# Two-layer decoder with three attention mixers and a SwiGLU feed-forward

A Trainium2 kernel in Tile, and a series of changes to it. Each change is traced through the code, then its result is given.

The kernel runs two decoder layers over 512 tokens: each step list in `STEPS` builds values, queries and heads for the three mixers, then the output projection and a layer norm; a feed-forward of 22 blocks and a second layer norm follow. `prep_one` loads a weight chunk by DMA into a `raw` tile, and `split` turns it into a high and a low float32r part, for all but two `wva` chunks in the `whi` and `wlo` rings of five, which `mm3` multiplies in three matmuls. Matmuls accumulate in eight PSUM banks shared out by `PB` as three `acc`, one `pv`, two `s` and two `tp`; ScalarE and VectorE empty them into `res` or into SBUF tiles whose tags have the slot counts in `BUFS`. The 22 `swiglu` outputs of a layer all stand in the code before the down projection that uses them, so `ACTS` spreads them over tags that the attention part has finished with. Tile orders the work mainly through data dependencies and slots: a tile takes its slot at its first write and gives it back after its last use, read or write.

## The inputs

The reference program's inputs, by name, type and shape:

~~~text
x: float32 [1, 512, 1024]
rel_bias: float32 [32, 10]
w_in: float32 [2, 1024, 2336]
q_norm_g: float32 [2, 256]
kv_norm_g: float32 [2, 128]
w_uq: float32 [2, 256, 576]
w_ukv: float32 [2, 128, 768]
diff_lambda: float32 [2, 4, 32]
subln_g: float32 [2, 64]
w_o: float32 [2, 1024, 1024]
ln1_g: float32 [2, 1024]
ln1_b: float32 [2, 1024]
ln2_g: float32 [2, 1024]
ln2_b: float32 [2, 1024]
w_gate: float32 [2, 1024, 2816]
w_up: float32 [2, 1024, 2816]
w_down: float32 [2, 2816, 1024]
~~~

## The kernel

This version passes the check below.

~~~python
import math
from contextlib import ExitStack
from functools import partial
import concourse.bass as bass
import concourse.tile as tile
from concourse import mybir
from concourse._compat import with_exitstack
F32 = mybir.dt.float32
F32R = mybir.dt.float32r
AF = mybir.ActivationFunctionType
ALU = mybir.AluOpType
PSUM = bass.MemoryType.PSUM
P = 128
S = 512
D = 1024
L = 2
NTB = S // P
FF = 2816
NFF = FF // P
ALPHA = (2 * L) ** 0.25
LN_EPS = 1e-5
LATENT_EPS = 1e-6
SUBLN_EPS = 1e-5
A_SCALE = 0.125
B_SCALE = 32 ** -0.5
C_SCALE = 96 ** -0.5
NEG = -3.0e38
WARM = 2
CHUNKS = {"wva": 768, "wa": 1024, "wvb": 1024, "wb": 1024, "wc": 832, "wu": 768, "woa": 768, "wo": 1024,
          "wgu": 1024, "wd": 1024}
STEPS = [("VA QA0 AH0 QA1 QA2 AH1 AH2 AH3 AH4 AH5 QB0 VB QB1 BH0 BH1 CI BN0 W0 CT BH2 W1 BH3 CV W2 BN1 "
          "CH0 CH1 CH2 CH3 CH4 W3 W4 CH5 W5 WC").split(),
         ("VA QA0 QA1 AH0 QA2 AH1 QB0 AH2 AH3 AH4 VB AH5 BH0 BH1 QB1 BH2 CI BN0 W0 W1 BH3 W2 CT CV BN1 "
          "CH0 CH1 CH2 CH3 CH4 W3 CH5 W4 W5 WC").split()]
BUFS = {"x": 4, "hd": 10, "v": 4, "vb": 4, "qk": 13, "e1": 3, "e2": 2, "e3": 2, "e4": 2, "m": 4, "pt": 5, "pu": 2, "bias": 4,
        "sm": 35, "sc": 35, "sr": 8, "st": 37}
PB = {"acc": 3, "pv": 1, "s": 2, "tp": 2}
ACTS = "qk qk qk e4 bias qk bias qk qk m qk e4 bias qk hd qk qk hd qk m e4 qk".split()
ENG = {"wva": "g", "wa": "g", "wvb": "v", "wb": "g", "wc": "v", "wu": "g", "woa": "g", "wo": "g", "wgu0": "v",
       "wgu1": "v", "hA": "v", "hB": "g", "hC": "g", "qC": "g", "latq": "s", "latkv": "s"}
EARLY = 4
WCB = "acc acc acc acc pv acc acc pv".split()
CUTS = [[576, 512, 704, 960], [512, 896, 576, 1024]]
PRIO = {"AH2": 70, "QB0": -30, "AH4": -60, "QA2": -120, "W3": 1000, "QB1": -100, "BH1": 1160, "CH2": 270,
        "AH5": 130, "AH0": -60, "QA0": 30, "VB": -70, "BH2": 30, "W1": 100, "BN1": -460, "QA1": 30, "AH1": 30,
        "BH3": 40, "CH4": -130, "W2": 60, "W0": -130, "CV": -300}
BANKS = [tag for tag, n in PB.items() for _ in range(n)]
@with_exitstack
def hybrid_decoder(ctx: ExitStack, tc: tile.TileContext, I, out):
    nc = tc.nc
    v, sc, gp, pe = nc.vector, nc.scalar, nc.gpsimd, nc.tensor
    const = ctx.enter_context(tc.tile_pool(name="const", bufs=1))
    wp = ctx.enter_context(tc.tile_pool(name="wp", bufs=1))
    sb = ctx.enter_context(tc.tile_pool(name="sb", bufs=1))
    ps = ctx.enter_context(tc.tile_pool(name="ps", bufs=1, space=PSUM))
    cnt = [0]
    def on(key):
        return {"v": v, "g": gp, "s": sc}[ENG.get(key, "v")]
    def nm(s):
        cnt[0] += 1
        return f"{s}_{cnt[0]}"
    def T(tag, shape, dt=F32):
        return sb.tile(shape, dt, tag=tag, name=nm(tag), bufs=BUFS[tag])
    def bank(tag):
        return ps.tile([P, 512], F32, tag="ps_" + tag, name=nm("ps" + tag), bufs=PB[tag])
    ident = const.tile([P, P], F32, name="ident")
    res = const.tile([P, NTB, D], F32, name="res")
    rope = const.tile([P, NTB, 64], F32, name="rope")
    pair = const.tile([P, 2], F32, name="pair")
    small = const.tile([P, L, 4], F32, name="small")
    mhalf = const.tile([P, 8], F32, name="mhalf")
    neglam = const.tile([P, L], F32, name="neglam")
    subg = const.tile([P, L], F32, name="subg")
    def parts(steps, l):
        n = {"VA": [("wva", i) for i in range(4)], "VB": [("wvb", i) for i in range(2)],
             "CI": [("wc", i) for i in range(4)], "CV": [("wu", i) for i in range(3)],
             "WC": [("wo", i) for i in range(2, 5)]}
        n.update({f"QA{p}": [("wa", 2 * p), ("wa", 2 * p + 1)] for p in range(3)})
        n.update({f"QB{p}": [("wb", 2 * p), ("wb", 2 * p + 1)] for p in range(2)})
        n.update({f"W{c}": [("woa", c)] for c in range(4)})
        n.update({f"W{c}": [("wo", c - 4)] for c in range(4, 6)})
        return [(name, l, i) for step in steps for name, i in n.get(step, ())]
    order = []
    for l in range(L):
        order += parts(STEPS[l], l)
        order += [("wgu", l, i) for i in range(2 * NFF)]
        order += [("wd", l, i) for i in range(NFF)]
    place = {key: n for n, key in enumerate(order)}
    ready, loads = {}, {}
    state = {"prepped": 0}
    DEPTH = 5
    def prep_one():
        n = state["prepped"]
        if n >= len(order):
            return
        state["prepped"] += 1
        name, l, i = order[n]
        w = CHUNKS[name]
        raw = wp.tile([P, 1024], F32, tag="raw", name=nm("raw"), bufs=2)
        loads[name, l, i] = nc.sync.dma_start(raw[:, :w], I[name][l, i])
        if name == "wva" and i < 2:
            hi, lo = ([T("qk", [P, 384], F32R) for _ in range(2)] for _ in range(2))
            for a in range(2):
                split(hi[a], lo[a], raw[:, a * 384:(a + 1) * 384])
            ready[n] = (hi, lo)
            return
        hi = wp.tile([P, 1024], F32R, tag="whi", name=nm("whi"), bufs=DEPTH)
        lo = wp.tile([P, 1024], F32R, tag="wlo", name=nm("wlo"), bufs=DEPTH)
        eng = on(f"wgu{i // 4}" if name == "wgu" else name) if n >= 6 else v
        scale = small[:, l, i:i + 1] if name == "wu" else None
        if scale is not None and eng is gp:
            v.tensor_scalar(raw[:, :w], raw[:, :w], scale, None, op0=ALU.mult)
            scale = None
        split(hi[:, :w], lo[:, :w], raw[:, :w], scale, eng)
        ready[n] = (hi, lo)
    def prep_until(key):
        while state["prepped"] <= place[key]:
            prep_one()
        return place[key]
    def chunks(*keys):
        first = min(place[k] for k in keys)
        while state["prepped"] < min(first + DEPTH, len(order)):
            prep_one()
        return [ready[place[k]] for k in keys]
    def split(hi, lo, src, scale=None, eng=v):
        if scale is None:
            sc.activation(hi, src, AF.Copy)
            eng.tensor_tensor(lo, src, hi.bitcast(F32), op=ALU.subtract)
        else:
            sc.activation(hi, src, AF.Copy, scale=scale)
            v.scalar_tensor_tensor(lo, src, scale, hi.bitcast(F32), op0=ALU.mult, op1=ALU.subtract)
    def mm3(o, a, b, first, last):
        (ah, al), (bh, bl) = a, b
        pe.matmul(o, ah, bh, start=first, stop=False)
        pe.matmul(o, ah, bl, start=False, stop=False)
        pe.matmul(o, al, bh, start=False, stop=last)
    X = {}
    def xt(k, lo, hi):
        return tuple(X[s][k // 4][:, k % 4, lo:hi] for s in ("h", "l"))
    def new_x():
        X["h"] = [T("x", [P, 4, S], F32R) for _ in range(2)]
        X["l"] = [T("x", [P, 4, S], F32R) for _ in range(2)]
    def project(o, key, lo=0, hi=S):
        (wh, wl), = chunks(key)
        for k in range(8):
            w = (wh[:, k * P:(k + 1) * P], wl[:, k * P:(k + 1) * P])
            mm3(o, w, xt(k, lo, hi), k == 0, k == 7)
    zero = T("m", [P, S])
    v.memset(zero, 0.0)
    warm = bank("s")
    for _ in range(WARM):
        pe.matmul(warm, zero[:, :P], zero, start=True, stop=True)
    new_x()
    first_v = [bank(t) for t in ("tp", "tp", "pv", "s")]
    for k in range(8):
        raw = T("hd", [P, S])
        nc.sync.dma_start(raw, I["xT"][k])
        split(X["h"][k // 4][:, k % 4, :], X["l"][k // 4][:, k % 4, :], raw)
        raw = T("qk", [P, 384])
        last_load = nc.sync.dma_start(raw, I["wva"][0, k // 2, :, (k % 2) * 384:(k % 2) * 384 + 384])
        if k % 2 == 0:
            ring = [wp.tile([P, 1024], F32R, tag=t, name=nm(t), bufs=DEPTH) for t in ("whi", "wlo")]
        w = tuple(a[:, (k % 2) * 384:(k % 2) * 384 + 384] for a in ring)
        split(*w, raw)
        for tb in range(NTB):
            mm3(first_v[tb][:, :384], xt(k, tb * P, tb * P + P), w, k == 0, k == 7)
    state["prepped"] = 4
    prep_until(("wa", 0, 1))
    nc.sync.dma_start(ident, I["ident"])
    nc.sync.dma_start(small, I["small"])
    nc.sync.dma_start(rope, I["rope"])
    nc.sync.dma_start(pair, I["pair"])
    v.memset(mhalf, -0.5)
    for l in range(L):
        lam_init = 0.8 - 0.6 * math.exp(-0.3 * l)
        t = T("m", [P, 2, 32])
        dl = T("m", [P, 128])
        nc.sync.dma_start(dl, I["lam"][l])
        dl = dl.rearrange("p (a b c) -> p a b c", a=2, b=2)
        v.tensor_tensor(t, dl[:, :, 0, :], dl[:, :, 1, :], op=ALU.mult)
        e = T("st", [P, 2])
        v.reduce_sum(e, t, axis=mybir.AxisListType.X)
        e2 = T("st", [P, 2])
        sc.activation(e2, e, AF.Exp)
        e3 = T("st", [P, 1])
        v.tensor_tensor(e3, e2[:, 1:2], e2[:, 0:1], op=ALU.subtract)
        v.tensor_scalar(neglam[:, l:l + 1], e3, -lam_init, None, op0=ALU.add)
        v.tensor_scalar(subg[:, l:l + 1], small[:, l, 3:4], 1.0 - lam_init, None, op0=ALU.mult)
    def softmax_block(q, k, bias, i):
        w = (i + 1) * P
        s = bank("s")
        if isinstance(q, tuple):
            mm3(s[:, :w], tuple(a[:, i * P:(i + 1) * P] for a in q), tuple(a[:, :w] for a in k), True, True)
        else:
            for n, kn in enumerate(k):
                pe.matmul(s[:, :w], q[:, i * P:(i + 1) * P], kn[:, :w], start=n == 0, stop=n == len(k) - 1)
        e = T(f"e{i + 1}", [P, w])
        m, den, rden = (T("sm", [P, 1]) for _ in range(3))
        v.tensor_tensor_reduce(out=e, in0=s[:, :w], in1=bias[:, S - w:], op0=ALU.add, op1=ALU.min,
                               scale=-1.0, scalar=-NEG, accum_out=m)
        sc.activation(e, e, AF.Exp, bias=m, scale=-1.0, accum_out=den)
        v.reciprocal(rden, den)
        return e, rden
    def softmax_map(q, k, bias):
        es = []
        for i in range(NTB):
            e, rden = softmax_block(q, k, bias, i)
            gp.tensor_scalar(e, e, rden, 1.0, op0=ALU.mult, op1=ALU.mult)
            es.append(e)
        return es
    def transposed(es):
        at = {0: (0, 0), 1: (1, 0), 3: (1, 384), 2: (2, 0)}
        width = (512, 512, 256)
        banks = []
        for n in range(3):
            b = bank("tp")
            for j in range(NTB):
                if at[j][0] == n:
                    for i in range(j, NTB):
                        c = at[j][1] + (i - j) * P
                        pe.transpose(b[:, c:c + P], es[i][:, j * P:(j + 1) * P], ident)
            hi, lo = (T("pt" if n < 2 else "pu", [P, width[n]], F32R) for _ in range(2))
            split(hi, lo, b[:, :width[n]])
            banks.append((hi, lo))
        return [tuple(a[:, at[j][1]:at[j][1] + S - j * P] for a in banks[at[j][0]]) for j in range(NTB)]
    def value_tile(acc, n=6, tag="v"):
        t = T(tag, [P, n // 2, 256], F32R)
        src = acc[:, :64 * n].rearrange("p (a s d) -> p a s d", s=2, d=64)
        halves = t.rearrange("p a (s d) -> p a s d", d=64)
        split(halves[:, :, 0::3, :], halves[:, :, 1:3, :], src)
        return t
    def value_tiles(n, chunk, width, blocks=range(NTB)):
        per = 8 // len(chunk)
        vt = []
        for tb in blocks:
            acc = bank("acc")
            for k in range(8):
                w = tuple(a[k % per] if isinstance(a, list) else a[:, (k % per) * width:(k % per + 1) * width]
                          for a in chunk[k // per])
                mm3(acc[:, :width], xt(k, tb * P, tb * P + P), w, k == 0, k == 7)
            vt.append(value_tile(acc, n, "vb" if n == 4 else "v"))
        return vt
    def qk_tile(key, scale):
        acc = bank("acc")
        project(acc, key)
        hi, lo = (T("qk", [P, S], F32R) for _ in range(2))
        split(hi, lo, acc, scale)
        return hi, lo
    def load(src, tag="bias"):
        b = T(tag, [P, S])
        nc.sync.dma_start(b, src)
        return b
    def heads_out(o, eng=v):
        hi, lo = (T("hd", [P, S], F32R) for _ in range(2))
        split(hi, lo, o, eng=eng)
        return hi, lo
    def layer_norm(tb, total, g, b, cut=512):
        r = res[:, tb, :]
        mean, var, rstd, shift = (T("st", [P, 1]) for _ in range(4))
        v.tensor_scalar(mean, total[:, 0:1], total[:, 1:2], -1.0 / D, op0=ALU.add, op1=ALU.mult)
        square = T("st", [P, 1])
        sc.activation(T("e4", [P, D], mybir.dt.bfloat16), r, AF.Square, bias=mean, accum_out=square)
        v.tensor_scalar(var, square, 1.0 / D, LN_EPS, op0=ALU.mult, op1=ALU.add)
        gp.tensor_tensor(rstd, var, mhalf[:, 0:1], op=ALU.pow)
        v.tensor_tensor(shift, mean, rstd, op=ALU.mult)
        c = r[:, 512:]
        sc.activation(c, c, AF.Identity, bias=shift, scale=rstd)
        c = r[:, :512]
        v.scalar_tensor_tensor(c, c, mean, g[0], op0=ALU.add, op1=ALU.mult)
        v.scalar_tensor_tensor(c, c, rstd, b[0], op0=ALU.mult, op1=ALU.add)
        for eng, lo, hi in ((gp, cut, D), (v, 512, cut)):
            if lo < hi:
                c = r[:, lo:hi]
                eng.tensor_tensor(c, c, g[1][:, lo - 512:hi - 512], op=ALU.mult)
                eng.tensor_tensor(c, c, b[1][:, lo - 512:hi - 512], op=ALU.add)
    def last_norm(tb, stats, g, b):
        mv, var, rstd = T("st", [P, 2]), T("st", [P, 1]), T("st", [P, 1])
        v.bn_aggr(mv, stats)
        v.tensor_scalar(var, mv[:, 1:2], LN_EPS, None, op0=ALU.add)
        gp.tensor_tensor(rstd, var, mhalf[:, 0:1], op=ALU.pow)
        halves = [res[:, tb, h * 512:(h + 1) * 512] for h in range(2)]
        for h in range(2):
            v.scalar_tensor_tensor(halves[h], halves[h], mv[:, 0:1], g[h], op0=ALU.subtract, op1=ALU.mult)
        c = halves[1][:, 256:]
        sc.activation(c, c, AF.Copy, scale=rstd)
        gp.tensor_tensor(c, c, b[1][:, 256:], op=ALU.add)
        v.scalar_tensor_tensor(halves[0], halves[0], rstd, b[0], op0=ALU.mult, op1=ALU.add)
        c = halves[1][:, :256]
        v.scalar_tensor_tensor(c, c, rstd, b[1][:, :256], op0=ALU.mult, op1=ALU.add)
    def to_x(tb, tag):
        for h in range(2):
            b = bank(tag)
            for a in range(4):
                c = h * 4 + a
                pe.transpose(b[:, a * P:(a + 1) * P], res[:, tb, c * P:(c + 1) * P], ident)
            src = b.rearrange("p (a t) -> p a t", a=4)
            split(X["h"][h][:, :, tb * P:(tb + 1) * P], X["l"][h][:, :, tb * P:(tb + 1) * P], src)
    def load_ln(l, which, tag):
        got = []
        for what in ("g", "b"):
            t = I["ln"]
            for h in range(2):
                row = ((l * 2 + which) * 2 + (what == "b")) * D + h * 512
                got.append(load(bass.AP(tensor=t.tensor, offset=t.offset + row, ap=[[0, P], [1, 512]]), tag))
        return got[:2], got[2:]
    for l in range(L):
        heads, vt, qk, memo = {}, {}, {}, {}
        def residual(lo, hi, tb, acc, first, total=None):
            r = res[:, tb, lo:hi]
            v.scalar_tensor_tensor(r, r, ALPHA if first else 1.0, acc, op0=ALU.mult, op1=ALU.add, accum_out=total)
        def output_share(c):
            (wh, wl), = chunks(("woa", l, c) if c < 4 else ("wo", l, c - 4))
            ks, n, lo = (range(0, 3), 256, c * 256) if c < 4 else (range(3, 5), 512, (c - 4) * 512)
            for tb in range(NTB):
                acc = bank("acc")[:, :n]
                for a, k in enumerate(ks):
                    w = (wh[:, a * n:(a + 1) * n], wl[:, a * n:(a + 1) * n])
                    mm3(acc, tuple(t[:, tb * P:(tb + 1) * P] for t in heads[k]), w, a == 0, k == ks[-1])
                residual(lo, lo + n, tb, acc, c < 4)
        def output_rest():
            wo = chunks(*[("wo", l, c) for c in range(2, 5)])
            g1 = load_ln(l, 0, "qk")
            new_x()
            accs = {}
            def part(u, ns):
                tb, half = divmod(u, 2)
                if u not in accs:
                    accs[u] = bank(WCB[u])
                for n in ns:
                    mm3(accs[u], tuple(a[:, tb * P:(tb + 1) * P] for a in heads[5 + n]),
                        tuple(a[:, half * 512:(half + 1) * 512] for a in wo[n]), n == 0, n == 2)
            for u in range(EARLY):
                part(u, (0, 1))
            for tb in range(NTB):
                total = T("st", [P, 2])
                for half in range(2):
                    u = 2 * tb + half
                    part(u, (2,) if u < EARLY else range(3))
                    residual(half * 512, half * 512 + 512, tb, accs[u], False, total[:, half:half + 1])
                layer_norm(tb, total, *g1, cut=CUTS[0][tb])
                to_x(tb, "tp")
        def values_a():
            vt["A"] = [value_tile(b) for b in first_v] if l == 0 else next_v
        def values_b():
            vt["B"] = value_tiles(4, chunks(*[("wvb", l, i) for i in range(2)]), 256)
            if l == 0:
                with tc.issue_after(loads[order[state["prepped"] - 1]].ins):
                    nc.sync.dma_start(res, I["x"].rearrange("(t p) d -> p t d", p=P))
        def queries(mixer, p):
            name, scale = ("wa", A_SCALE) if mixer == "A" else ("wb", B_SCALE)
            q, k = qk_tile((name, l, 2 * p), scale), qk_tile((name, l, 2 * p + 1), None)
            n, heights, stacks = {"A": (2, 64, ((0, 1), (0, 1), (1, 0))),
                                  "B": (4, 32, ((0, 1, 0, 1), (0, 0, 1, 1)))}[mixer]
            for m in range(n - 1, -1, -1):
                tiles = [T("qk", [P, S], F32R) for _ in stacks]
                for i, (t, which) in enumerate(zip(tiles, stacks)):
                    for g, w in enumerate(which):
                        nc.sync.dma_start(t[heights * g:heights * (g + 1)].bitcast(F32),
                                          (k if i else q)[w][heights * m:heights * (m + 1)].bitcast(F32))
                qk[mixer, p, m] = tiles
        def weighted(mixer, h, pT):
            p, s = h // 2, h % 2
            acc = bank("pv")
            for j in range(NTB):
                va = vt[mixer][j][:, p, 128 * s:128 * s + 128]
                for n, part in enumerate(pT[j]):
                    pe.matmul(acc[:, j * P:], va, part, start=j + n == 0, stop=j + n == NTB)
            if s:
                memo[mixer, p] = T("hd", [P, S])
            o = memo[mixer, p]
            mine, other = slice(64 * s, 64 * s + 64), slice(64 - 64 * s, 128 - 64 * s)
            sc.activation(o[mine], acc[other], AF.Copy)
            v.tensor_tensor(o[mine], o[mine], acc[mine], op=ALU.add)
            return o
        def head_a(h):
            p, s = h // 2, h % 2
            if h == 1:
                memo["lnc"] = load(I["lnc"], "m")
            q, *k = qk["A", p, s]
            b = load(I["bias"][h])
            gp.tensor_tensor(b, b, memo["lnc"], op=ALU.add)
            es = softmax_map(q, k, b)
            o = weighted("A", h, transposed(es))
            if s == 0:
                heads[p] = heads_out(o, on("hA"))
        def head_b(h):
            p, s = h // 2, h % 2
            b = load(I["bias"][6 + h])
            es = []
            for i in range(NTB):
                (q1, *k1), (q2, *k2) = qk["B", p, 2 * s], qk["B", p, 2 * s + 1]
                e, r1 = softmax_block(q1, k1, b, i)
                e2, r2 = softmax_block(q2, k2, b, i)
                gp.tensor_scalar(e2, e2, r2, neglam[:, l:l + 1], op0=ALU.mult, op1=ALU.mult)
                v.scalar_tensor_tensor(e, e, r1, e2, op0=ALU.mult, op1=ALU.add)
                es.append(e)
            weighted("B", h, transposed(es))
        def norm_b(p):
            o, sq = memo["B", p], T("hd", [P, S])
            sc.activation(sq, o, AF.Square)
            ss = bank("pv")
            for i in range(NTB):
                pe.matmul(ss[:, 2 * i:2 * i + 2], sq[:, i * P:(i + 1) * P], pair, start=True, stop=True)
            ms, rstd = T("st", [P, 8]), T("st", [P, 8])
            v.tensor_scalar(ms, ss[:, 0:8], 1.0 / 64.0, SUBLN_EPS, op0=ALU.mult, op1=ALU.add)
            gp.tensor_tensor(rstd, ms, mhalf, op=ALU.pow)
            wide = T("hd", [P, S])
            v.tensor_copy(wide.rearrange("p (a d) -> p a d", d=64), rstd.unsqueeze(2).to_broadcast([P, 8, 64]))
            b = bank("pv")
            for i in range(NTB):
                pe.transpose(b[:, i * P:(i + 1) * P], wide[:, i * P:(i + 1) * P], ident)
            v.scalar_tensor_tensor(o, o, subg[:, l:l + 1], b, op0=ALU.mult, op1=ALU.mult)
            heads[3 + p] = heads_out(o, on("hB"))
        def latents():
            wc = chunks(*[("wc", l, i) for i in range(4)])
            memo["c"] = []
            for tb in range(NTB):
                acc = bank("acc")
                for k in range(8):
                    w = tuple(a[:, (k % 2) * 416:(k % 2) * 416 + 416] for a in wc[k // 2])
                    mm3(acc[:, :416], xt(k, tb * P, tb * P + P), w, k == 0, k == 7)
                junk, c = T("m", [P, 384]), T("m", [P, 512])
                ss, ep, rstd = (T("sc", [P, 2]) for _ in range(3))
                for n, (lo, hi) in enumerate(((0, 256), (256, 384))):
                    sc.activation(junk[:, lo:hi], acc[:, lo:hi], AF.Square, accum_out=ss[:, n:n + 1])
                    v.tensor_scalar(ep[:, n:n + 1], ss[:, n:n + 1], 1.0 / (hi - lo), LATENT_EPS,
                                    op0=ALU.mult, op1=ALU.add)
                gp.tensor_tensor(rstd, ep, mhalf[:, 0:2], op=ALU.pow)
                for n, (lo, hi) in enumerate(((0, 256), (256, 384))):
                    if on(("latq", "latkv")[n]) is sc:
                        sc.activation(c[:, lo:hi], acc[:, lo:hi], AF.Copy, scale=rstd[:, n:n + 1])
                    else:
                        v.tensor_scalar(c[:, lo:hi], acc[:, lo:hi], rstd[:, n:n + 1], None, op0=ALU.mult)
                t1, t2 = T("sr", [P, 32]), T("sr", [P, 32])
                v.tensor_tensor(t1, acc[:, 384:416], rope[:, tb, 0:32], op=ALU.mult)
                v.tensor_tensor(t2[:, 0:16], acc[:, 400:416], rope[:, tb, 32:48], op=ALU.mult)
                v.tensor_tensor(t2[:, 16:32], acc[:, 384:400], rope[:, tb, 48:64], op=ALU.mult)
                for r in range(4):
                    gp.tensor_tensor(c[:, 384 + 32 * r:416 + 32 * r], t1, t2, op=ALU.add)
                memo["c"].append(c)
        def latents_t():
            cT = [T("x", [P, 4, S], F32R) for _ in range(2)]
            for tb, c in enumerate(memo["c"]):
                b = bank("acc")
                for a in range(4):
                    pe.transpose(b[:, a * P:(a + 1) * P], c[:, a * P:(a + 1) * P], ident)
                split(*(t[:, :, tb * P:(tb + 1) * P] for t in cT), b.rearrange("p (a t) -> p a t", a=4))
            memo["cT"] = cT
        def values_c():
            memo["wu"] = chunks(*[("wu", l, i) for i in range(3)])
            memo["mask"] = load(I["cmask"])
            memo["cs"] = [load(I["cs"][:, s, :]) for s in range(2)]
            vt["C"] = []
            for tb in range(NTB):
                acc = bank("acc")
                mm3(acc[:, :384], tuple(a[:, 2, tb * P:tb * P + P] for a in memo["cT"]),
                    tuple(a[:, 384:768] for a in memo["wu"][2]), True, True)
                vt["C"].append(value_tile(acc))
        def head_c(h):
            p, s = h // 2, h % 2
            cT, wu = memo["cT"], memo["wu"]
            if s:
                memo["kn"] = bank("acc")
                mm3(memo["kn"], tuple(a[:, p * P:(p + 1) * P] for a in wu[2]), tuple(a[:, 2, :] for a in cT),
                    True, True)
            n, r = slice(64 * s, 64 * s + 64), slice(64 - 64 * s, 128 - 64 * s)
            if p == 0:
                memo["k", s] = tuple(T("qk", [P, S], F32R) for _ in range(2))
                for a, k in enumerate(memo["k", s]):
                    gp.tensor_scalar(k[r], cT[a][r, 3, :], 1.0, 1.0, op0=ALU.mult, op1=ALU.mult)
            k = memo["k", s]
            split(k[0][n], k[1][n], memo["kn"][n])
            qp = bank("acc")
            for a in range(2):
                mm3(qp, tuple(t[:, h * P:(h + 1) * P] for t in wu[a]), tuple(t[:, a, :] for t in cT), a == 0, a == 1)
            qf = T("m", [P, S])
            v.tensor_tensor(qf, qp, memo["cs"][s], op=ALU.mult)
            q = tuple(T("qk", [P, S], F32R) for _ in range(2))
            split(*q, qf, eng=on("qC"))
            if h == 4:
                last_head(q, k)
                return
            es = softmax_map(q, k, memo["mask"])
            o = weighted("C", h, transposed(es))
            if h == 5:
                heads[7] = tuple(T("hd", [P, S], F32R) for _ in range(2))
                split(*(a[64:] for a in heads[7]), o[64:], eng=gp)
            elif s == 0:
                heads[5 + p] = heads_out(o, on("hC"))
        def last_head(q, k):
            acc, o = bank("pv"), memo["C", 2]
            for i in range(NTB):
                e, rden = softmax_block(q, k, memo["mask"], i)
                gp.tensor_scalar(e, e, rden, 1.0, op0=ALU.mult, op1=ALU.mult)
                w, t = (i + 1) * P, slice(i * P, (i + 1) * P)
                b = bank("tp")
                for j in range(i + 1):
                    pe.transpose(b[:, j * P:(j + 1) * P], e[:, j * P:(j + 1) * P], ident)
                parts = tuple(T("pt", [P, w], F32R) for _ in range(2))
                split(*parts, b[:, :w])
                for j in range(i + 1):
                    for n, part in enumerate(parts):
                        pe.matmul(acc[:, t], vt["C"][j][:, 2, :128], part[:, j * P:(j + 1) * P],
                                  start=j + n == 0, stop=j + n == i + 1)
                sc.activation(o[:64, t], acc[64:, t], AF.Copy)
                v.tensor_tensor(o[:64, t], o[:64, t], acc[:64, t], op=ALU.add)
                split(*(a[:64, t] for a in heads[7]), o[:64, t])
        steps = {"VA": values_a, "VB": values_b, "CI": latents, "CT": latents_t, "CV": values_c, "WC": output_rest}
        steps.update({f"QA{p}": partial(queries, "A", p) for p in range(3)})
        steps.update({f"QB{p}": partial(queries, "B", p) for p in range(2)})
        steps.update({f"AH{h}": partial(head_a, h ^ 1) for h in range(6)})
        steps.update({f"BH{h}": partial(head_b, h ^ 1) for h in range(4)})
        steps.update({f"CH{h}": partial(head_c, h ^ 1) for h in range(6)})
        steps.update({f"BN{p}": partial(norm_b, p) for p in range(2)})
        steps.update({f"W{c}": partial(output_share, c) for c in range(6)})
        for step in STEPS[l]:
            tc.cur_priority -= PRIO.get(step, 0)
            steps[step]()
            tc.cur_priority += PRIO.get(step, 0)
        act = []
        tags = ACTS
        def swiglu(m, gps, ups):
            s = T("m", [P, S])
            sc.activation(s, gps, AF.Silu)
            a = T(tags[m], [P, S])
            v.tensor_tensor(a, ups, s, op=ALU.mult)
            act.append(a)
        first = [bank(t) for t in BANKS[:4]]
        for lo in (0, 256):
            for n in range(4):
                project(first[n][:, lo:lo + 256], ("wgu", l, n), lo, lo + 256)
        for m in range(2):
            swiglu(m, first[2 * m], first[2 * m + 1])
        for m in range(2, NFF):
            gps, ups = bank("acc"), bank("acc")
            project(gps, ("wgu", l, 2 * m))
            project(ups, ("wgu", l, 2 * m + 1))
            swiglu(m, gps, ups)
        LAST = 3 if l + 1 < L else 5
        banks = [bank(t) for t in BANKS]
        def act_split(k):
            hi, lo = (T("hd", [P, S], F32R) for _ in range(2))
            split(hi, lo, act[k])
            return hi, lo
        def down(k, a, w, tb, half, first, last):
            mm3(banks[2 * tb + half], tuple(x[:, tb * P:(tb + 1) * P] for x in a),
                tuple(x[:, half * 512:(half + 1) * 512] for x in w), first, last)
        for k in range(NFF - LAST):
            w, = chunks(("wd", l, k))
            a = act_split(k)
            for tb in range(NTB):
                for half in range(2):
                    down(k, a, w, tb, half, k == 0, False)
        ks = range(NFF - LAST, NFF)
        ws = chunks(*[("wd", l, k) for k in ks])
        acts = [act_split(k) for k in ks]
        g2 = load_ln(l, 1, "pt")
        if l + 1 < L:
            wva = [ready[prep_until(("wva", l + 1, i))] for i in range(4)]
            next_v = []
        for tb in range(NTB):
            total = T("st", [P, 2])
            final = l + 1 == L and tb == NTB - 1
            stats = T("st", [P, 2, 6]) if final else None
            for half in range(2):
                for n, k in enumerate(ks):
                    down(k, acts[n], ws[n], tb, half, False, n == LAST - 1)
                r = res[:, tb, half * 512:(half + 1) * 512]
                v.scalar_tensor_tensor(r, r, ALPHA, banks[2 * tb + half], op0=ALU.mult, op1=ALU.add,
                                       accum_out=total[:, half:half + 1])
                if final:
                    v.bn_stats(stats[:, half, :], r)
            if final:
                last_norm(tb, stats, *g2)
            else:
                layer_norm(tb, total, *g2, cut=CUTS[1][tb])
            if l + 1 < L:
                if tb == 0:
                    new_x()
                to_x(tb, "acc")
                next_v += value_tiles(6, wva, 384, [tb])
            else:
                for half in range(2):
                    c = slice(half * 512, (half + 1) * 512)
                    nc.sync.dma_start(out[tb * P:(tb + 1) * P, c], res[:, tb, c])
def _bucket(dist):
    import numpy as np
    d = np.maximum(dist, 0)
    df = np.maximum(d, 1).astype(np.float32)
    large = 16 + (np.log(df / np.float32(16)) / np.float32(math.log(128.0)) * np.float32(16)).astype(np.int32)
    return np.where(d < 16, d, np.minimum(large, 31))
def _layout(inp):
    import numpy as np
    f = {k: np.asarray(a) for k, a in inp.items()}
    out = {}
    x = f["x"].reshape(S, D)
    out["x"] = x
    out["xT"] = x.T.reshape(8, P, S)
    def cols(w, width):
        n = w.shape[2] // width
        return w.reshape(L, w.shape[1] // P, P, n, width).transpose(0, 3, 2, 1, 4).reshape(L, n, P, -1)
    def ksplit(w, n):
        return w.reshape(L, n, -1, P, w.shape[2]).transpose(0, 1, 3, 2, 4).reshape(L, n, P, -1)
    w_in = f["w_in"]
    qa = cols(w_in[:, :, 0:384], P)
    ka = cols(w_in[:, :, 384:768], P)
    out["wa"] = np.stack([qa, ka], 2).reshape(L, 6, P, 1024)
    out["wva"] = ksplit(w_in[:, :, 768:1152], 4)
    qb = cols(w_in[:, :, 1152:1408], P)
    kb = cols(w_in[:, :, 1408:1664], P)
    out["wb"] = np.stack([qb, kb], 2).reshape(L, 4, P, 1024)
    out["wvb"] = ksplit(w_in[:, :, 1664:1920], 2)
    out["wc"] = ksplit(w_in[:, :, 1920:2336], 4)
    uq = f["w_uq"].reshape(L, 256, 6, 96)
    nope, r1, r2 = uq[..., :64], uq[..., 64:80], uq[..., 80:96]
    even = np.concatenate([nope, r1, r2, r2, r1], -1)
    odd = np.concatenate([r1, r2, r2, r1, nope], -1)
    heads = [even[:, :, h] if h % 2 == 0 else odd[:, :, h] for h in range(6)]
    uq = np.concatenate(heads, -1).reshape(L, 2, P, 768)
    ukv = f["w_ukv"].reshape(L, P, 6, 128)
    ukv = np.concatenate([ukv[..., :64].reshape(L, P, 384), ukv[..., 64:].reshape(L, P, 384)], -1)
    out["wu"] = np.concatenate([uq, ukv[:, None]], 1)
    wo = f["w_o"].reshape(L, 8, P, D)
    out["woa"] = wo[:, :3].reshape(L, 3, P, 4, 256).transpose(0, 3, 2, 1, 4).reshape(L, 4, P, 768)
    wob = wo[:, 3:5].reshape(L, 2, P, 2, 512).transpose(0, 3, 2, 1, 4).reshape(L, 2, P, D)
    out["wo"] = np.concatenate([wob, wo[:, 5:]], 1)
    out["wgu"] = np.stack([cols(f["w_gate"], P), cols(f["w_up"], P)], 2).reshape(L, 2 * NFF, P, 1024)
    out["wd"] = f["w_down"].reshape(L, NFF, P, D)
    out["ln"] = np.stack([np.stack([f["ln1_g"], f["ln1_b"]], 1), np.stack([f["ln2_g"], f["ln2_b"]], 1)], 1)
    small = np.empty((P, L, 4), f["x"].dtype)
    for l in range(L):
        small[:, l, 0:2] = f["q_norm_g"][l].reshape(2, P).T
        small[:, l, 2] = f["kv_norm_g"][l]
        small[:, l, 3] = np.tile(f["subln_g"][l], 2)
    out["small"] = small
    out["lam"] = np.broadcast_to(f["diff_lambda"].reshape(L, 1, 128), (L, P, 128))
    dist = np.arange(P)[:, None] + 384 - np.arange(S)[None, :]
    count = (dist <= 128).astype(np.int32) + (dist % 4 == 0) + (dist % 16 == 0)
    count = np.where(dist >= 0, count, 0)
    table = f["rel_bias"][_bucket(dist)]
    bias = np.empty((10, P, S), table.dtype)
    for h in range(10):
        keep = count > 0 if h < 6 else dist >= 0
        bias[h] = np.where(keep, table[:, :, h], np.float32(NEG))
    out["bias"] = bias
    out["lnc"] = np.log(np.maximum(count, 1)).astype(np.float32)
    out["cmask"] = np.where(dist >= 0, 0.0, NEG).astype(np.float32)
    inv = np.float32(10000.0) ** (-np.arange(16, dtype=np.float32) / np.float32(16))
    ang = (np.arange(S, dtype=np.float32)[:, None] * inv[None, :]).astype(np.float64)
    cos, sin = np.cos(ang), np.sin(ang)
    rope = np.concatenate([cos, cos, -sin, sin], 1).astype(np.float32)
    out["rope"] = rope.reshape(NTB, P, 64).transpose(1, 0, 2)
    rot = np.concatenate([cos, cos, -sin, sin], 1).T * C_SCALE
    flat = np.full((64, S), C_SCALE)
    out["cs"] = np.stack([np.concatenate([flat, rot]), np.concatenate([rot, flat])], 1).astype(np.float32)
    out["ident"] = np.eye(P, dtype=np.float32)
    out["pair"] = np.kron(np.eye(2), np.ones((64, 1))).astype(np.float32)
    return {k: np.ascontiguousarray(a) for k, a in out.items()}
def kernel(**inputs):
    import concourse.bacc as _bacc
    from concourse.bass_utils import run_bass_kernel_spmd as _run
    arrays = {f"in_{k}": a for k, a in _layout(inputs).items()}
    nc = _bacc.Bacc("TRN2", target_bir_lowering=False, num_devices=1)
    aps = {k[3:]: nc.dram_tensor(k, a.shape, mybir.dt.from_np(a.dtype), kind="ExternalInput").ap()
           for k, a in arrays.items()}
    out = nc.dram_tensor("out_0", (S, D), F32, kind="ExternalOutput").ap()
    with tile.TileContext(nc, schedule_with_timeline_sim=True) as tc:
        hybrid_decoder(tc, aps, out)
    r = _run(nc, [arrays], core_ids=[0])
    return r.results[0]["out_0"].reshape(1, S, D)
~~~

## The check

Each version is built for the chip and then run in the instruction-level simulator with its race detector on. The run must end, and the outputs must be finite and agree with the reference within bounds. A version can fail by a data race (a PSUM bank conflict among them), a semaphore race, a deadlock, NaN or inf, wrong values, a read of memory that it has not written, or a refusal by the build. The simulator fills memory that was never written with NaN and refuses most reads of bytes that still belong to an earlier tile. Tile gives a tile its slot at its first write; tiles of one tag take their slots in the order in which the code first writes them, while other ready work may be reordered; a deadlock over slots is found when the kernel is built.

## Change 1, to the kernel above

This one passes the check and is taken as given; a later change starts from it.

~~~diff
--- before.py
+++ after.py
@@ -287,7 +287,7 @@
         v.scalar_tensor_tensor(halves[0], halves[0], rstd, b[0], op0=ALU.mult, op1=ALU.add)
         c = halves[1][:, :256]
         v.scalar_tensor_tensor(c, c, rstd, b[1][:, :256], op0=ALU.mult, op1=ALU.add)
-    def to_x(tb, tag):
+    def to_x(tb, tag, also=None):
         for h in range(2):
             b = bank(tag)
             for a in range(4):
~~~

## Change 2, to the kernel above

~~~diff
--- before.py
+++ after.py
@@ -52,6 +52,9 @@
     const = ctx.enter_context(tc.tile_pool(name="const", bufs=1))
     wp = ctx.enter_context(tc.tile_pool(name="wp", bufs=1))
     sb = ctx.enter_context(tc.tile_pool(name="sb", bufs=1))
+    now = {}
+    OF_A = ("hd", "v", "vb", "qk", "e1", "e2", "e3", "m", "pt", "pu", "bias", "sm", "sc", "sr")
+    FB = {"a": 22, "fm": 4, "fh": 10, "ln": 4, "wv": 8}
     ps = ctx.enter_context(tc.tile_pool(name="ps", bufs=1, space=PSUM))
     cnt = [0]
     def on(key):
@@ -60,7 +63,14 @@
         cnt[0] += 1
         return f"{s}_{cnt[0]}"
     def T(tag, shape, dt=F32):
-        return sb.tile(shape, dt, tag=tag, name=nm(tag), bufs=BUFS[tag])
+        if tag in FB:
+            return now["F"].tile(shape, dt, tag=tag, name=nm(tag), bufs=FB[tag])
+        return (now["A"] if tag in OF_A else sb).tile(shape, dt, tag=tag, name=nm(tag), bufs=BUFS[tag])
+    def scope(name):
+        now[name] = now["stack"] = tc.alloc_tile_pool(name=name + str(cnt[0]), bufs=1, reuse_waits="tile")
+    def close():
+        now["stack"].release()
+    scope("A")
     def bank(tag):
         return ps.tile([P, 512], F32, tag="ps_" + tag, name=nm("ps" + tag), bufs=PB[tag])
     ident = const.tile([P, P], F32, name="ident")
@@ -119,7 +129,8 @@
         return place[key]
     def chunks(*keys):
         first = min(place[k] for k in keys)
-        while state["prepped"] < min(first + DEPTH, len(order)):
+        limit = len(order) if keys[0][0] != "wd" or keys[0][1] + 1 == L else place["wva", keys[0][1] + 1, 0]
+        while state["prepped"] < min(first + DEPTH, limit):
             prep_one()
         return [ready[place[k]] for k in keys]
     def split(hi, lo, src, scale=None, eng=v):
@@ -304,6 +315,14 @@
                 got.append(load(bass.AP(tensor=t.tensor, offset=t.offset + row, ap=[[0, P], [1, 512]]), tag))
         return got[:2], got[2:]
     for l in range(L):
+        if l:
+            close()
+            scope("A")
+            tc.cur_priority -= 400
+            wva = [ready[prep_until(("wva", l, i))] for i in range(4)]
+            for tb in range(NTB):
+                next_v += value_tiles(6, wva, 384, [tb])
+            tc.cur_priority += 400
         heads, vt, qk, memo = {}, {}, {}, {}
         def residual(lo, hi, tb, acc, first, total=None):
             r = res[:, tb, lo:hi]
@@ -517,12 +536,14 @@
             tc.cur_priority -= PRIO.get(step, 0)
             steps[step]()
             tc.cur_priority += PRIO.get(step, 0)
+        close()
+        scope("F")
         act = []
         tags = ACTS
         def swiglu(m, gps, ups):
-            s = T("m", [P, S])
+            s = T("fm", [P, S])
             sc.activation(s, gps, AF.Silu)
-            a = T(tags[m], [P, S])
+            a = T("a", [P, S])
             v.tensor_tensor(a, ups, s, op=ALU.mult)
             act.append(a)
         first = [bank(t) for t in BANKS[:4]]
@@ -539,7 +560,7 @@
         LAST = 3 if l + 1 < L else 5
         banks = [bank(t) for t in BANKS]
         def act_split(k):
-            hi, lo = (T("hd", [P, S], F32R) for _ in range(2))
+            hi, lo = (T("fh", [P, S], F32R) for _ in range(2))
             split(hi, lo, act[k])
             return hi, lo
         def down(k, a, w, tb, half, first, last):
@@ -554,9 +575,8 @@
         ks = range(NFF - LAST, NFF)
         ws = chunks(*[("wd", l, k) for k in ks])
         acts = [act_split(k) for k in ks]
-        g2 = load_ln(l, 1, "pt")
+        g2 = load_ln(l, 1, "ln")
         if l + 1 < L:
-            wva = [ready[prep_until(("wva", l + 1, i))] for i in range(4)]
             next_v = []
         for tb in range(NTB):
             total = T("st", [P, 2])
@@ -578,11 +598,11 @@
                 if tb == 0:
                     new_x()
                 to_x(tb, "acc")
-                next_v += value_tiles(6, wva, 384, [tb])
             else:
                 for half in range(2):
                     c = slice(half * 512, (half + 1) * 512)
                     nc.sync.dma_start(out[tb * P:(tb + 1) * P, c], res[:, tb, c])
+    close()
 def _bucket(dist):
     import numpy as np
     d = np.maximum(dist, 0)
~~~

The change splits working tiles between alternately opened pools A and F, stops `wd` prefetch before the next layer's `wva`, and prepares `wva` and its value tiles in the new A. Two things are to be checked: whether no `prep_one` call for the next layer's `wva` runs before that A opens, and whether the `qk`, `whi` and `wlo` slots suffice for `wva` there.

The feed-forward calls `chunks` with `wgu` and `wd` keys. The last `wgu` key plus `DEPTH` of 5 reaches only the first `wd` chunks. For a `wd` key of layer 0, `limit` is `place["wva", 1, 0]`, so `prep_one` stops after the last `wd` chunk. The next call that passes this point is `prep_until(("wva", l, i))`, printed after `scope("A")`. No `wva` tile of layer 1 is therefore made before its A is open.

In that A, chunks 0 and 1 of `wva` take eight of thirteen `qk` slots and come first in the tag's order. Chunks 2 and 3 take two of five `whi` and `wlo` slots, beside `wd` 19 to 21. The slots suffice.

The four `value_tiles` calls share three `acc` slots, and each bank is freed by writing a `v` tile of A. Those bytes wait for F's `fm`, `a`, `fh` and `ln`, whose readers are `swiglu`, `act_split`, `down` and `layer_norm`, or past F's end for tiles of the first A, which are read in layer 0's steps or before them. None of these readers needs a value tile of layer 1, so each bank is freed and the fourth call proceeds.

Verdict: it passes the check.

Result: the version passed the check.

## Change 3, on top of change 1

~~~diff
--- before.py
+++ after.py
@@ -32,7 +32,7 @@
           "CH0 CH1 CH2 CH3 CH4 W3 W4 CH5 W5 WC").split(),
          ("VA QA0 QA1 AH0 QA2 AH1 QB0 AH2 AH3 AH4 VB AH5 BH0 BH1 QB1 BH2 CI BN0 W0 W1 BH3 W2 CT CV BN1 "
           "CH0 CH1 CH2 CH3 CH4 W3 CH5 W4 W5 WC").split()]
-BUFS = {"x": 4, "hd": 10, "v": 4, "vb": 4, "qk": 13, "e1": 3, "e2": 2, "e3": 2, "e4": 2, "m": 4, "pt": 5, "pu": 2, "bias": 4,
+BUFS = {"x": 4, "hd": 9, "v": 4, "vb": 4, "qk": 13, "e1": 3, "e2": 2, "e3": 2, "e4": 2, "m": 4, "pt": 5, "pu": 2, "bias": 4,
         "sm": 35, "sc": 35, "sr": 8, "st": 37}
 PB = {"acc": 3, "pv": 1, "s": 2, "tp": 2}
 ACTS = "qk qk qk e4 bias qk bias qk qk m qk e4 bias qk hd qk qk hd qk m e4 qk".split()
@@ -113,6 +113,25 @@
             scale = None
         split(hi[:, :w], lo[:, :w], raw[:, :w], scale, eng)
         ready[n] = (hi, lo)
+    pend = {}
+    def combined(l, m, slot):
+        if slot == 0:
+            a = wp.tile([P, 1024], F32, tag="raw", name=nm("raw"), bufs=2)
+            b, d = T("w", [P, 1024]), T("w", [P, 1024])
+            nc.sync.dma_start(a, I["wgu"][l, 2 * m])
+            nc.sync.dma_start(b, I["wgu"][l, 2 * m + 1])
+            v.tensor_tensor(d.rearrange("p (a c) -> p a c", a=2), b[:, :512].unsqueeze(1).to_broadcast([P, 2, 512]),
+                            a.rearrange("p (a c) -> p a c", a=2), op=ALU.subtract)
+            pend[l, m] = (a, b, d)
+        a, b, d = pend[l, m]
+        w = 512 if slot == 2 else 1024
+        hi = wp.tile([P, 1024], F32R, tag="whi", name=nm("whi"), bufs=DEPTH)[:, :w]
+        lo = wp.tile([P, 1024], F32R, tag="wlo", name=nm("wlo"), bufs=DEPTH)[:, :w]
+        if slot == 3:
+            v.tensor_tensor(b[:, :512], a[:, :512], d[:, 512:], op=ALU.subtract)
+            v.tensor_tensor(b[:, 512:], b[:, 512:], b[:, :512], op=ALU.subtract)
+        split(hi, lo, (a, d, b[:, 512:], b)[slot])
+        return hi, lo
     def prep_until(key):
         while state["prepped"] <= place[key]:
             prep_one()
@@ -129,11 +148,11 @@
         else:
             sc.activation(hi, src, AF.Copy, scale=scale)
             v.scalar_tensor_tensor(lo, src, scale, hi.bitcast(F32), op0=ALU.mult, op1=ALU.subtract)
-    def mm3(o, a, b, first, last):
+    def mm3(o, a, b, first, last, parts=False):
         (ah, al), (bh, bl) = a, b
-        pe.matmul(o, ah, bh, start=first, stop=False)
-        pe.matmul(o, ah, bl, start=False, stop=False)
-        pe.matmul(o, al, bh, start=False, stop=last)
+        pe.matmul(o, ah, bh, start=first, stop=False, skip_group_check=parts)
+        pe.matmul(o, ah, bl, start=False, stop=False, skip_group_check=parts)
+        pe.matmul(o, al, bh, start=False, stop=last, skip_group_check=parts)
     X = {}
     def xt(k, lo, hi):
         return tuple(X[s][k // 4][:, k % 4, lo:hi] for s in ("h", "l"))
~~~

The change cuts `hd` from ten slots to nine, defines `combined`, and passes `skip_group_check=parts` through `mm3`. Two things are to be checked: whether nine `hd` slots let `act_split` free an `e4` slot for the third `e4` tile that `ACTS` asks of `swiglu`, and whether the last five `act_split` pairs of the final layer can all get `hd` slots.

`ACTS` gives tag `e4` to outputs 3, 11 and 20, and `e4` has two slots, so output 20 waits until `act_split(3)` has read output 3. In code order the `hd` tiles are outputs 14 and 17, then the pairs of `act_split(0)` onward. Nine slots hold the two outputs, three whole pairs and the `hi` of the fourth. Its `lo`, whose subtraction is the last read of output 3, has no slot.

A pair is freed when `down` has used it for all eight `banks`, three of them `acc`. The `ups` bank of output 20 keeps one `acc` slot until `v.tensor_tensor(a, ups, s, op=ALU.mult)` writes that output. Two slots remain, for `banks[0]` and `banks[1]`; `banks[2]` waits. So output 20 waits for `lo`, `lo` for a pair, the pair for `banks[2]`, and `banks[2]` for output 20.

At the second place five pairs want ten slots. The pair for `k` 17 feeds 24 matmuls that use no other pair, so it can be freed for the tenth tile. Layer 0 is already stuck before that.

Verdict: it deadlocks.

Result: the version deadlocked.

~~~text
DeadlockException: Deadlock detected!
Tile bias_1476_6388 (needed by I-6389, InstDMACopy from kernel.py::270) is waiting for a slot of tag 'bias' of pool 'sb' (bufs=4); all of that tag's slots are held by bias_1032_3866, bias_1052_3998, bias_1112_4394, bias_1426_6216.
Tile hd_1230_5107 (needed by I-5109, InstTensorTensor from kernel.py::147) is waiting for a slot of tag 'hd' of pool 'sb' (bufs=9); all of that tag's slots are held by hd_1132_4526, hd_1162_4724, hd_1214_5004, hd_1215_5005, hd_1219_5038, hd_1220_5039, hd_1224_5072, hd_1225_5073, hd_1229_5106.
Tile e4_1192_4922 (needed by I-4923, InstTensorTensor from kernel.py::545) is waiting for a slot of tag 'e4' of pool 'sb' (bufs=2); all of that tag's slots are held by e4_1022_3800, e4_1102_4328.
[cut]
~~~

## Change 4, to the kernel above

~~~diff
--- before.py
+++ after.py
@@ -35,7 +35,8 @@
 BUFS = {"x": 4, "hd": 10, "v": 4, "vb": 4, "qk": 13, "e1": 3, "e2": 2, "e3": 2, "e4": 2, "m": 4, "pt": 5, "pu": 2, "bias": 4,
         "sm": 35, "sc": 35, "sr": 8, "st": 37}
 PB = {"acc": 3, "pv": 1, "s": 2, "tp": 2}
-ACTS = "qk qk qk e4 bias qk bias qk qk m qk e4 bias qk hd qk qk hd qk m e4 qk".split()
+PLAIN = 2
+ACTS = "qk qk m m qk qk m qk qk hd m hd qk hd qk qk e4 qk qk e4 qk qk".split()
 ENG = {"wva": "g", "wa": "g", "wvb": "v", "wb": "g", "wc": "v", "wu": "g", "woa": "g", "wo": "g", "wgu0": "v",
        "wgu1": "v", "hA": "v", "hB": "g", "hC": "g", "qC": "g", "latq": "s", "latkv": "s"}
 EARLY = 4
@@ -52,6 +53,9 @@
     const = ctx.enter_context(tc.tile_pool(name="const", bufs=1))
     wp = ctx.enter_context(tc.tile_pool(name="wp", bufs=1))
     sb = ctx.enter_context(tc.tile_pool(name="sb", bufs=1))
+    now = {}
+    OF_A = ("vb", "e1", "e2", "e3", "pt", "pu", "bias")
+    FB = {"S": 6, "w": 2}
     ps = ctx.enter_context(tc.tile_pool(name="ps", bufs=1, space=PSUM))
     cnt = [0]
     def on(key):
~~~

The change reassigns the tags in `ACTS` that hold the `swiglu` outputs and defines `PLAIN`, `now`, `OF_A` and `FB`. Two things are to be checked: whether the four `m` slots suffice for the outputs tagged `m` together with the temporary `s` of each `swiglu` call, and whether the new names leave the pool and slot count of every tile unchanged.

The new `ACTS` gives tag `m` to outputs 2, 3, 6 and 10, and `swiglu` also takes an `m` tile for `s` on every call. An output keeps its slot until `act_split` reads it. After output 6 three of the four slots are held. Calls 7 to 9 use the fourth for `s` and give it back. Call 10 puts `s` in the fourth, and its output needs a fifth.

The `s` of call 10 is freed by the very multiply that must write output 10. Outputs 2, 3 and 6 are freed by `act_split`, which writes `hd` tiles. Outputs 9, 11 and 13 carry tag `hd` and stand before every `act_split` tile of the layer in that tag's order. Output 11 needs its own `s`, an `m` tile that comes after output 10. So output 10 waits for `act_split(2)`, that for output 11, and that for output 10.

At the second place, `T` still reads `sb` and `BUFS[tag]`, so `now`, `OF_A` and `FB` move no tile. The circle over `m` stands in layer 0 regardless.

Verdict: it deadlocks.

Result: the version deadlocked.

~~~text
DeadlockException: Deadlock detected!
Tile bias_1594_6756 (needed by I-6757, InstDMACopy from kernel.py::255) is waiting for a slot of tag 'bias' of pool 'sb' (bufs=4); all of that tag's slots are held by bias_1426_6216, bias_1476_6388, bias_1529_6585, bias_1561_6669.
Tile m_1092_4262 (needed by I-4263, InstTensorTensor from kernel.py::530) is waiting for a slot of tag 'm' of pool 'sb' (bufs=4); all of that tag's slots are held by m_1012_3734, m_1022_3800, m_1052_3998, m_1091_4260.
Tile psacc_1103_4330 (needed by I-4338, InstMatmult from kernel.py::138) is waiting for a slot of tag 'ps_acc' of pool 'ps' (bufs=3); all of that tag's slots are held by psacc_1084_4199, psacc_1093_4264, psacc_1094_4265.
[cut]
~~~

## Change 5, to the kernel above

~~~diff
--- before.py
+++ after.py
@@ -35,7 +35,8 @@
 BUFS = {"x": 4, "hd": 10, "v": 4, "vb": 4, "qk": 13, "e1": 3, "e2": 2, "e3": 2, "e4": 2, "m": 4, "pt": 5, "pu": 2, "bias": 4,
         "sm": 35, "sc": 35, "sr": 8, "st": 37}
 PB = {"acc": 3, "pv": 1, "s": 2, "tp": 2}
-ACTS = "qk qk qk e4 bias qk bias qk qk m qk e4 bias qk hd qk qk hd qk m e4 qk".split()
+PLAIN = 2
+ACTS = "qk qk m m qk qk m qk qk hd m hd qk hd qk qk e4 qk qk e4 qk qk".split()
 ENG = {"wva": "g", "wa": "g", "wvb": "v", "wb": "g", "wc": "v", "wu": "g", "woa": "g", "wo": "g", "wgu0": "v",
        "wgu1": "v", "hA": "v", "hB": "g", "hC": "g", "qC": "g", "latq": "s", "latkv": "s"}
 EARLY = 4
~~~

The change reassigns the tags in `ACTS` under which the `swiglu` outputs are held and defines the constant `PLAIN`. Two things are to be checked: whether the thirteen outputs tagged `qk` can all get slots after the `g1` tiles of `output_rest`, and whether each `swiglu` call can hold its `s` and its output while earlier outputs keep their `m` slots.

Tag `qk` has thirteen slots, and `ACTS` now asks it for thirteen outputs. The four `g1` tiles are read by `layer_norm` for `tb` 0 to 3. `swiglu(0)` reads a bank that `project` fills for tokens 256 to 511 too, which needs `to_x(3)`, and that reads what `layer_norm` wrote for `tb` 3. The `g1` slots are therefore free before output 0, and the thirteen outputs fit.

Tag `m` has four slots. Outputs 2, 3 and 6 hold three until `act_split` reads them, and each call also takes an `m` tile for `s`. Call 10 writes `s` into the fourth slot, and `ACTS[10]` is `m` as well, so its output has none.

That `s` is freed only by the multiply that writes output 10. The other three wait for `act_split`, whose `hd` tiles come in tag order after outputs 9, 11 and 13. Output 11 needs an `s` that follows output 10 in the order of `m`. Output 10 thus waits on `act_split(2)`, which waits on output 11, which waits on output 10, and none of the three can move.

Verdict: it deadlocks.

Result: the version deadlocked.

~~~text
DeadlockException: Deadlock detected!
Tile bias_1594_6756 (needed by I-6757, InstDMACopy from kernel.py::252) is waiting for a slot of tag 'bias' of pool 'sb' (bufs=4); all of that tag's slots are held by bias_1426_6216, bias_1476_6388, bias_1529_6585, bias_1561_6669.
Tile m_1092_4262 (needed by I-4263, InstTensorTensor from kernel.py::527) is waiting for a slot of tag 'm' of pool 'sb' (bufs=4); all of that tag's slots are held by m_1012_3734, m_1022_3800, m_1052_3998, m_1091_4260.
Tile psacc_1103_4330 (needed by I-4338, InstMatmult from kernel.py::135) is waiting for a slot of tag 'ps_acc' of pool 'ps' (bufs=3); all of that tag's slots are held by psacc_1084_4199, psacc_1093_4264, psacc_1094_4265.
[cut]
~~~
